# Pool side of the convolution buffers, the placement of the last modulation column work, and the interleaving of filler units in the mLSTM state loop

A Trainium2 kernel in Tile, reviewed for correctness before it was run.

## The reference

~~~python
import jax, jax.numpy as jnp
from jax import lax
import numpy as np
D_MODEL = 1024
BATCH = 1
SEQ = 1024
DEPTH = 2
GRID_W = 64
CTX_LEN = 256
N_MIXERS = 2
D_FF = 4 * D_MODEL
CONV_W = 3
ML_HEADS = 8
ML_DV = D_MODEL // ML_HEADS
ML_DQK = ML_DV // 2
ML_QK_COLS = 2 * ML_HEADS * ML_DQK
ML_QKV_COLS = ML_QK_COLS + ML_HEADS * ML_DV
ML_PROJ_COLS = ML_QKV_COLS + ML_HEADS * ML_DV
ML_CHUNK = 128
EPS = 1e-6
N_CONV_LAYERS = (DEPTH + N_MIXERS - 1) // N_MIXERS
N_MLSTM_LAYERS = DEPTH // N_MIXERS
kernel_name = 'hybrid_shortconv_mlstm_dit'
def _rmsnorm(x, w):
    x32 = x.astype(jnp.float32)
    y = x32 * lax.rsqrt(jnp.mean(x32 * x32, axis=-1, keepdims=True) + EPS)
    return y.astype(x.dtype) * w
def _modulate(h, shift, scale):
    return h * (1 + scale) + shift
def _dwconv_centred(u, w, axis):
    n = u.shape[axis]
    half = CONV_W // 2
    pad = [(0, 0)] * u.ndim
    pad[axis] = (half, CONV_W - 1 - half)
    up = jnp.pad(u, pad)
    out = w[0] * lax.slice_in_dim(up, 0, n, axis=axis)
    for j in range(1, CONV_W):
        out = out + w[j] * lax.slice_in_dim(up, j, j + n, axis=axis)
    return out
def _short_conv_mixer(h, w_in, conv_w, w_out, rows):
    bsz, t_len, d = h.shape
    b_gate, c_gate, u = jnp.split(h @ w_in, 3, axis=-1)
    u = c_gate * u
    if rows is None:
        y = _dwconv_centred(u, conv_w, axis=1)
    else:
        y = _dwconv_centred(u.reshape(bsz, rows, GRID_W, d), conv_w, axis=2).reshape(bsz, t_len, d)
    return (b_gate * y) @ w_out
def _sqrelu_mlp(h, w1, w2):
    return jnp.square(jax.nn.relu(h @ w1)) @ w2
def _mlstm_inputs(h, w_qkvo, w_if, b_if, with_o):
    bsz, t_len, _ = h.shape
    p = h @ (w_qkvo if with_o else w_qkvo[:, :ML_QKV_COLS])
    q = p[..., :ML_HEADS * ML_DQK]
    k = p[..., ML_HEADS * ML_DQK:ML_QK_COLS]
    v = p[..., ML_QK_COLS:ML_QKV_COLS]
    o = p[..., ML_QKV_COLS:] if with_o else None
    def heads(a, dh):
        return a.reshape(bsz, t_len, ML_HEADS, dh).transpose(0, 2, 1, 3).astype(jnp.float32)
    q = heads(q, ML_DQK) * (ML_DQK ** -0.5)
    k = heads(k, ML_DQK)
    v = heads(v, ML_DV)
    g = (jnp.einsum('btd,rdg->rbgt', h, w_if) + b_if[:, None, :, None]).astype(jnp.float32)
    ig = g[:, :, :ML_HEADS]
    lf = jax.nn.log_sigmoid(g[:, :, ML_HEADS:])
    return q, k, v, o, ig, lf
def _mlstm_scan(q, k, v, ig, lf, state, with_output):
    bsz, nh, t_len, _ = q.shape
    dv = v.shape[-1]
    nc = t_len // ML_CHUNK
    def chunks(a):
        a = a.reshape(a.shape[:2] + (nc, ML_CHUNK) + a.shape[3:])
        return jnp.moveaxis(a, 2, 0)
    xs = (chunks(q), chunks(k), chunks(v), chunks(ig), chunks(lf))
    tri = jnp.tril(jnp.ones((ML_CHUNK, ML_CHUNK), dtype=bool))
    def body(carry, inp):
        c_mat, n_vec, m = carry
        qc, kc, vc, ic, fc = inp
        b = jnp.cumsum(fc, axis=-1)
        out = None
        if with_output:
            logd = b[..., :, None] - b[..., None, :] + ic[..., None, :]
            logd = jnp.where(tri, logd, -jnp.inf)
            inter = b + m[..., None]
            m_t = jnp.maximum(inter, jnp.max(logd, axis=-1))
            s = jnp.einsum('bhtd,bhsd->bhts', qc, kc) * jnp.exp(logd - m_t[..., None])
            w_inter = jnp.exp(inter - m_t)
            num = jnp.einsum('bhts,bhsv->bhtv', s, vc) + w_inter[..., None] * jnp.einsum('bhtd,bhdv->bhtv', qc, c_mat)
            den = jnp.sum(s, axis=-1) + w_inter * jnp.einsum('bhtd,bhd->bht', qc, n_vec)
            out = num / jnp.maximum(jnp.abs(den), jnp.exp(-m_t))[..., None]
        b_last = b[..., -1]
        dec = b_last[..., None] - b + ic
        m_new = jnp.maximum(b_last + m, jnp.max(dec, axis=-1))
        wk = jnp.exp(dec - m_new[..., None])
        a = jnp.exp(b_last + m - m_new)
        c_new = a[..., None, None] * c_mat + jnp.einsum('bhsd,bhsv->bhdv', kc * wk[..., None], vc)
        n_new = a[..., None] * n_vec + jnp.einsum('bhs,bhsd->bhd', wk, kc)
        return (c_new, n_new, m_new), out
    state, hs = lax.scan(body, state, xs)
    if with_output:
        hs = jnp.moveaxis(hs, 0, 2).reshape(bsz, nh, t_len, dv)
    return hs, state
def _mlstm_readout(h, o, norm_w, w_out):
    bsz, nh, t_len, dv = h.shape
    h = h.transpose(0, 2, 1, 3)
    h = h * lax.rsqrt(jnp.mean(h * h, axis=-1, keepdims=True) + EPS)
    h = h.reshape(bsz, t_len, nh * dv).astype(o.dtype) * norm_w
    return (jax.nn.sigmoid(o) * h) @ w_out
def _mlstm_mixer(hx, hc, w_qkvo, w_if, b_if, norm_w, w_out, ctx_out):
    qx, kx, vx, ox, igx, lfx = _mlstm_inputs(hx, w_qkvo, w_if, b_if, True)
    qc, kc, vc, oc, igc, lfc = _mlstm_inputs(hc, w_qkvo, w_if, b_if, ctx_out)
    bsz = hx.shape[0]
    zero = (jnp.zeros((bsz, ML_HEADS, ML_DQK, ML_DV), jnp.float32),
            jnp.zeros((bsz, ML_HEADS, ML_DQK), jnp.float32),
            jnp.zeros((bsz, ML_HEADS), jnp.float32))
    hx_sum = 0.0
    hc_sum = 0.0
    for r in range(2):
        if r == 0:
            flip = lambda a: a
        else:
            flip = lambda a: jnp.flip(a, axis=2)
        hc_r, st = _mlstm_scan(flip(qc), flip(kc), flip(vc), flip(igc[r]), flip(lfc[r]), zero, ctx_out)
        hx_r, _ = _mlstm_scan(flip(qx), flip(kx), flip(vx), flip(igx[r]), flip(lfx[r]), st, True)
        hx_sum = hx_sum + flip(hx_r)
        if ctx_out:
            hc_sum = hc_sum + flip(hc_r)
    yx = _mlstm_readout(hx_sum, ox, norm_w, w_out)
    yc = _mlstm_readout(hc_sum, oc, norm_w, w_out) if ctx_out else None
    return yx, yc
def setup_inputs(seed: int = 0) -> dict:
    key = jax.random.key(seed)
    ks = jax.random.split(key, 20)
    f32 = jnp.float32
    def nrm(k, shape, fan_in):
        return jax.random.normal(k, shape, f32) * (fan_in ** -0.5)
    x = jax.random.normal(ks[0], (BATCH, SEQ, D_MODEL), f32)
    c = jax.random.normal(ks[1], (BATCH, D_MODEL), f32)
    ctx = jax.random.normal(ks[2], (BATCH, CTX_LEN, D_MODEL), f32)
    c_ctx = jax.random.normal(ks[3], (D_MODEL,), f32)
    norm_w = 1.0 + 0.02 * jax.random.normal(ks[4], (DEPTH, 4, D_MODEL), f32)
    mod_w = nrm(ks[5], (DEPTH, D_MODEL, 6 * D_MODEL), D_MODEL)
    mod_b = 0.01 * jax.random.normal(ks[6], (DEPTH, 6 * D_MODEL), f32)
    mlp_w1 = nrm(ks[7], (DEPTH, D_MODEL, D_FF), D_MODEL)
    mlp_w2 = nrm(ks[8], (DEPTH, D_FF, D_MODEL), D_FF)
    conv_w_in = nrm(ks[9], (N_CONV_LAYERS, D_MODEL, 3 * D_MODEL), D_MODEL)
    conv_w = nrm(ks[10], (N_CONV_LAYERS, CONV_W, D_MODEL), CONV_W)
    conv_w_out = nrm(ks[11], (N_CONV_LAYERS, D_MODEL, D_MODEL), D_MODEL)
    ml_w_qkvo = nrm(ks[12], (N_MLSTM_LAYERS, D_MODEL, ML_PROJ_COLS), D_MODEL)
    ml_w_if = nrm(ks[13], (N_MLSTM_LAYERS, 2, D_MODEL, 2 * ML_HEADS), D_MODEL)
    ig_b = 0.1 * jax.random.normal(ks[14], (N_MLSTM_LAYERS, 2, ML_HEADS), f32)
    fg_b = jnp.linspace(3.0, 6.0, ML_HEADS, dtype=f32) + 0.1 * jax.random.normal(ks[15], (N_MLSTM_LAYERS, 2, ML_HEADS), f32)
    ml_b_if = jnp.concatenate([ig_b, fg_b], axis=-1)
    ml_norm_w = 1.0 + 0.02 * jax.random.normal(ks[16], (N_MLSTM_LAYERS, ML_HEADS * ML_DV), f32)
    ml_w_out = nrm(ks[17], (N_MLSTM_LAYERS, ML_HEADS * ML_DV, D_MODEL), ML_HEADS * ML_DV)
    return {'x': x, 'c': c, 'ctx': ctx, 'c_ctx': c_ctx, 'norm_w': norm_w, 'mod_w': mod_w, 'mod_b': mod_b,
            'mlp_w1': mlp_w1, 'mlp_w2': mlp_w2, 'conv_w_in': conv_w_in, 'conv_w': conv_w,
            'conv_w_out': conv_w_out, 'ml_w_qkvo': ml_w_qkvo, 'ml_w_if': ml_w_if, 'ml_b_if': ml_b_if,
            'ml_norm_w': ml_norm_w, 'ml_w_out': ml_w_out}
def reference(x, c, ctx, c_ctx, norm_w, mod_w, mod_b, mlp_w1, mlp_w2, conv_w_in, conv_w, conv_w_out,
              ml_w_qkvo, ml_w_if, ml_b_if, ml_norm_w, ml_w_out):
    rows = x.shape[1] // GRID_W
    silu_c = jax.nn.silu(c)[:, None, :]
    silu_cc = jax.nn.silu(c_ctx)
    cx = ctx
    for i in range(DEPTH):
        last = i == DEPTH - 1
        kind = i % N_MIXERS
        j = i // N_MIXERS
        nw = norm_w[i]
        mx = jnp.split(silu_c @ mod_w[i] + mod_b[i], 6, axis=-1)
        hx = _modulate(_rmsnorm(x, nw[0]), mx[0], mx[1])
        need_ctx = (not last) or kind == 1
        if need_ctx:
            mc = jnp.split(silu_cc @ mod_w[i] + mod_b[i], 6, axis=-1)
            hc = _modulate(_rmsnorm(cx, nw[0]), mc[0], mc[1])
        if kind == 0:
            yx = _short_conv_mixer(hx, conv_w_in[j], conv_w[j], conv_w_out[j], rows)
            yc = _short_conv_mixer(hc, conv_w_in[j], conv_w[j], conv_w_out[j], None) if not last else None
        else:
            yx, yc = _mlstm_mixer(hx, hc, ml_w_qkvo[j], ml_w_if[j], ml_b_if[j], ml_norm_w[j], ml_w_out[j],
                                  not last)
        x = x + mx[2] * _rmsnorm(yx, nw[1])
        x = x + mx[5] * _rmsnorm(_sqrelu_mlp(_modulate(_rmsnorm(x, nw[2]), mx[3], mx[4]), mlp_w1[i], mlp_w2[i]), nw[3])
        if not last:
            cx = cx + mc[2] * _rmsnorm(yc, nw[1])
            cx = cx + mc[5] * _rmsnorm(_sqrelu_mlp(_modulate(_rmsnorm(cx, nw[2]), mc[3], mc[4]), mlp_w1[i], mlp_w2[i]), nw[3])
    return x
_drawn_inputs = setup_inputs
def setup_inputs(seed=0):
    import zlib
    import numpy as np
    out = dict(_drawn_inputs(seed))
    spreads = {}
    factors = {}
    for name, (base, spread) in spreads.items():
        noise = np.random.default_rng([zlib.crc32(name.encode()), seed]).standard_normal(out[name].shape)
        drawn = base * np.exp(spread * noise) if base else spread * noise
        out[name] = __import__('jax').numpy.asarray(drawn.astype(out[name].dtype))
    for name, factor in factors.items():
        out[name] = (out[name] * factor).astype(out[name].dtype)
    return out
~~~

## The kernel before

This version passed the check below.

Parts that the change does not touch are left out, as marked.

~~~python
from contextlib import ExitStack
import concourse.bass as bass
import concourse.tile as tile
from concourse import mybir
from concourse.masks import make_identity
from concourse._compat import with_exitstack
F32 = mybir.dt.float32
F32R = mybir.dt.float32r
AF = mybir.ActivationFunctionType
ALU = mybir.AluOpType
PSUM = bass.MemoryType.PSUM
P = 128
D = 1024
KD = D // P
CTX = 256
SEQ = 1024
TOK = CTX + SEQ
NT = TOK // P
NCT = CTX // P
DFF = 4096
EPS = 1e-6
HEADS = 8
PASSES = ((0, 0), (0, 1), (1, 0))
C_NORM = 0
C_MODB = 64
C_CONV = 160
C_MLN = 184
C_C = 192
C_GB = 208
N_COLS = 209
# ... lines 31 to 50 left out
):
    nc = tc.nc
    pool = lambda name, **kw: tc.tile_pool(name=name, reuse_waits="tile", **kw)
    cpool = ctx.enter_context(pool("const", bufs=1))
    ident = cpool.tile([P, P], F32, name="ident")
    make_identity(nc, ident)
    cols = cpool.tile([P, N_COLS], F32, name="cols")
    nc.sync.dma_start(cols, cols_in)
    sel = cpool.tile([4, 2], F32, name="sel")
    nc.vector.tensor_add(sel, ident[0:4, 0:4:2], ident[0:4, 1:4:2])
    mhalf = cpool.tile([P, 8], F32, name="mhalf")
    nc.gpsimd.memset(mhalf, -0.5)
    AB = cpool.tile([P, 2, 2, 2, 2, 8], F32, name="AB")
    hold = {}
    def new_hT(es):
        hold["hT"] = es.enter_context(pool("hT", bufs=1, side="right")).tile([P, KD, 2, TOK], F32R, name="hT")
# ... lines 67 to 74 left out
    ad_d = tc.dram_tile([2, HEADS, NT], F32, name="ad_d")
    rawp = ctx.enter_context(pool("raw", bufs=3))
    ringA = ctx.enter_context(pool("ringA", bufs=1))
    small = ctx.enter_context(pool("small", bufs=4))
    acc = ctx.enter_context(pool("acc", bufs=6, space=PSUM))
    tp = ctx.enter_context(pool("tp", bufs=2, space=PSUM))
    NA = 8
    ring = {"n": 0, "slots": []}
# ... lines 83 to 85 left out
    def slot(shape):
        pl, i = ring["slots"][ring["n"] % len(ring["slots"])]
        ring["n"] += 1
        return pl.tile(shape, F32R, tag=f"w{i}", name=f"w{i}")
    latest = {}
    def behind(es, *instructions):
        for i in instructions:
            es.enter_context(tc.issue_after(i.ins))
    def split(src, n):
        w = [slot([P, n]) for _ in range(2)]
# ... lines 96 to 98 left out
    def load_w(src, rp=rawp):
        n = src.shape[-1]
        raw = rp.tile([P, 1024], F32, tag="raw", name="raw")[:, 0:n]
        nc.sync.dma_start(raw, src)
        return split(raw, n)
    def piece(src):
# ... lines 105 to 107 left out
        return w
    def mm_feat(ps, w, t0, n):
        for k in range(KD):
            for i, (a, b) in enumerate(PASSES):
                nc.tensor.matmul(
                    ps,
                    w[a][:, k * P : (k + 1) * P],
                    hold["hT"][:, k, b, t0 : t0 + n],
                    start=(k == 0 and i == 0),
                    stop=(k == KD - 1 and i == 2),
                )
    sig = small.tile([P, 16], F32, tag="sig", name="sig", bufs=1)
    nc.scalar.activation(sig, cols[:, C_C : C_C + 16], AF.Sigmoid)
    sil = cpool.tile([P, 16], F32, name="sil")
    nc.vector.tensor_mul(sil, sig, cols[:, C_C : C_C + 16])
    c4 = cpool.tile([P, KD, 4], F32R, name="c4")
    sil4 = cpool.tile([P, KD, 4], F32, name="sil4")
    nc.gpsimd.memset(sil4, 0.0)
    DIRECT = (0, 1, 2, 3)
# ... lines 127 to 131 left out
    def mod_cols(l, p, src, nv, tp):
# ... lines 133 to 140 left out
        cc = small.tile([P, 2, 8], F32, tag="cc", name="cc", bufs=2)
# ... lines 142 to 145 left out
        g = small.tile([P, 2, 8], F32, tag="cc", name="g", bufs=2)
        nc.vector.tensor_mul(g[:, 0:nv], cc[:, 0:nv], nw)
        pt = tp.tile([P, 512], F32, tag="tp", name="pg")
        nc.tensor.transpose(pt[0 : 8 * nv, 0:P], g[:, 0:nv].rearrange("p v k -> p (v k)"), ident)
        gr = small.tile([16, P], F32, tag="gr", name="gr", bufs=1)
        nc.scalar.copy(gr[0 : 8 * nv], pt[0 : 8 * nv, 0:P])
        nc.sync.dma_start(gate_d[l, n, 0:nv].rearrange("v (k c) -> (v k) c", c=P), gr[0 : 8 * nv])
    def mod_chunk(kk, tp, P0, rps):
        srcs = [mod0[kk, :, h * 1024 : (h + 1) * 1024] for h in range(2)]
        ps = tp.tile([P, 512], F32, tag="tp", name="mod")
        if kk in DIRECT:
            ws = [rps[h].tile([P, 1024], F32, tag="raw", name="raw") for h in range(2)]
# ... lines 158 to 172 left out
        row = P0.tile([4, 256], F32, tag="row", name="row")
# ... lines 174 to 181 left out
        cc = small.tile([P, 2], F32, tag="cc0", name="cc0", bufs=2)
        nc.vector.tensor_add(cc, ps[:, 258:260], mb(1))
        nc.vector.scalar_tensor_tensor(AB[:, 0, 0, 0, :, kk], cc, 1.0, nw, ALU.add, ALU.mult)
    def mod_dve(l, p, tp, MD, T):
        nv = 2 if l == 0 or p < 2 else 1
        ac = []
        mc = small.tile([P, 2, 8], F32, tag="mc", name="mc", bufs=2)
        def rows(k):
            if k == 0:
                ac.extend(MD.tile([P, D], F32, tag=f"macc{v}", name="macc") for v in range(nv))
            raw = T.tile([P, D], F32, tag="tmp", name="mraw", bufs=3)
# ... lines 193 to 199 left out
        def column(v):
            for h in range(2):
                pt = tp.tile([P, 512], F32, tag="tp", name="pm")
# ... lines 203 to 213 left out
    def rstd_of(ss, n, scale=1.0 / D):
        r = small.tile([P, 8], F32, tag="rstd", name="rstd", bufs=8)
# ... lines 216 to 218 left out
    def unit(xt, xn, jk):
        ss = small.tile([P, 1], F32, tag="ss", name="ss")
# ... lines 221 to 223 left out
    def pre_norm(xts, xns, junk, t, l, n, T, tp):
# ... lines 225 to 227 left out
        W = nt * P
# ... lines 229 to 231 left out
        def rest(tp=tp, tag="tp"):
            for k0 in range(0, KD, per):
                pt = tp.tile([P, 512], F32, tag=tag, name="pt")
                val = T.tile([P, per, W], F32, tag="val", name="val")
# ... lines 236 to 251 left out
    def post_norm(ys, xsrc, G, T, tt):
        xt = T.tile([P, D], F32, tag="xt", name="xt")
        nc.sync.dma_start(xt, xsrc)
        ss = small.tile([P, 2], F32, tag="ss2", name="ss2")
        for h in range(2):
            nc.scalar.activation(tt[:, h * 512 : (h + 1) * 512], ys[h], AF.Square, accum_out=ss[:, h : h + 1])
        s1 = small.tile([P, 1], F32, tag="ss", name="s1")
# ... lines 259 to 265 left out
    class Gates:
        def __init__(self, T, l, n):
            self.T, self.l, self.n, self.v = T, l, n, None
        def __call__(self, t):
            v = 1 if t < NCT else 0
            if v != self.v:
                self.v = v
                self.G = self.T.tile([P, D], F32, tag="G", name="G", bufs=1)
                nc.sync.dma_start(self.G, gate_d[self.l, self.n, v].partition_broadcast(P))
            return self.G
    PIECE = {1: 0, 2: 1, 4: 2, 5: 3, 6: 4, 7: 5, 3: 6}
# ... lines 277 to 281 left out
    def pre_norm2(xns, t, l, tp):
        v = 1 if t < NCT else 0
        def rest(A, c0, pl, tag, m):
            for k0 in range(0, 4, m):
                val, S = [pl.tile([P, 4, m, P], F32, tag=tag, name=nm, bufs=4 if l and m == 1 else 3) for nm in ("val2", "S2")]
                for kk in range(m):
                    pt = tp.tile([P, 512], F32, tag="tp", name="pt2")
# ... lines 289 to 308 left out
    def out_proj(l, zsrc, held, wsrc, tiles, xsrc, xdst, T, X, Z, acc, tp, G, A, early):
        ws = [load_w(wsrc[k * P : (k + 1) * P, :]) for k in range(3)]
        later, xns, left = None, [], []
        for t in tiles:
            zs = Z.tile([P, 2, KD, P], F32R, tag="zs", name="zs")
            last = held(t)
            nz = KD - len(last)
            zt = (Z if l else rawp).tile([P, nz * P if l else 1024], F32, tag="zt" if l else "raw", name="zt")
# ... lines 317 to 325 left out
            ps = [acc.tile([P, 512], F32, tag="acc", name=f"op{h}") for h in range(2)]
            for k in range(KD):
                for h in range(2):
                    for i, (a, b) in enumerate(PASSES):
                        nc.tensor.matmul(
                            ps[h],
                            zs[:, a, k, :],
                            ws[k][b][:, h * 512 : (h + 1) * 512],
                            start=(k == 0 and i == 0),
                            stop=(k == KD - 1 and i == 2),
                        )
            if later is not None:
                later()
            tt = X.tile([P, D], F32, tag="xn", name="tt", bufs=4)
# ... lines 340 to 342 left out
            ss = small.tile([P, 1], F32, tag="ss", name="ss")
# ... lines 344 to 356 left out
    NQ = DFF // P // 2
    def up_weights(l, q, M=None):
        raw = []
        for j in range(2):
            r = rawp.tile([P, 1024], F32, tag="raw", name="raw")
# ... lines 362 to 364 left out
        if M is None:
            tw = rawp.tile([P, 1024], F32, tag="raw", name="tw0")
            t2, t3 = tw[:, 0:512], tw[:, 512:1024]
        else:
            t2, t3 = [M.tile([P, 512], F32, tag="tw", name="tw", bufs=2) for _ in range(2)]
# ... lines 370 to 381 left out
    def up_group(l, q, w, A, n, c0, tiles, acc):
        def prod(ps, i, first):
            for k in range(4):
                for j, (a, b) in enumerate(PASSES):
                    nc.tensor.matmul(
                        ps if len(A.shape) == 5 else ps.rearrange("p (g c) -> p g c", g=2),
                        w[i][:, a, k * P : (k + 1) * P],
                        A[:, PIECE[i], b, k, :] if len(A.shape) == 5 else A[:, :, PIECE[i], b, k, :],
                        start=(first and k == 0 and j == 0),
                        stop=(k == 3 and j == 2),
                        skip_group_check=not first,
                    )
        bank = lambda nm: acc.tile([P, 512], F32, tag="acc", name=nm)[:, 0:n]
        st, u2, sa, sb = tiles(n)
        r11, r12, r22, c21 = [sa[:, i] for i in range(3)] + [sb[:, 2]]
        X, Y, Z, W = bank("psX"), bank("psY"), bank("psZ"), bank("psW")
# ... lines 398 to 427 left out
    def one_tile(pl):
        def tiles(n):
            st = pl.tile([P, 7, n], F32, tag="st7", name="st7", bufs=1)
            return st, st[:, 6], st[:, 0:3], st[:, 3:7]
        return tiles
    def three_tiles(pl):
        def tiles(n):
            u2 = pl.tile([P, 512], F32, tag="u2", name="u2s")[:, 0:n]
            sa = pl.tile([P, 3, 512], F32, tag="sa", name="sa")[:, :, 0:n]
            sb = pl.tile([P, 4, 512], F32, tag="sb", name="sb")[:, :, 0:n]
            return None, u2, sa, sb
        return tiles
    def down_sums(l, k, M):
        r = []
        for j in range(2):
            r.append(M.tile([P, 1024], F32, tag=f"rw{j}", name="rw", bufs=1))
            nc.sync.dma_start(r[j], w2[l, (2 * k + j) * P : (2 * k + j + 1) * P, :])
        (b11, b12), (b21, b22) = [(x[:, 0:512], x[:, 512:1024]) for x in r]
        t3 = M.tile([P, 512], F32, tag="tw", name="t3", bufs=2)
# ... lines 447 to 454 left out
    def mlp_up(l, A0, A1, both, sX, left, S1, acc):
# ... lines 456 to 461 left out
        up_group(l, 1, w, A0, n0, 0, one_tile(S1), acc)
        sX.close()
        with pool("M", bufs=1, side="right") as M:
            tiles = one_tile(M) if both is None else three_tiles(M)
            up_group(l, 1, w, A1, n1, n0, tiles, acc)
# ... lines 467 to 480 left out
    def mlp_down(l, pairs, xsrc, finish, T, H, Y, acc, G):
        NP = len(pairs)
        quarter = lambda nm: Y.tile([P, NP, 512], F32, name=nm)
        p1, u2, u4, c22 = quarter("p1"), quarter("u2"), quarter("u4"), quarter("c22")
        def w_piece(i, k):
            row = lambda j: w2[l, (2 * k + j) * P : (2 * k + j + 1) * P, :]
            src = {1: row(0)[:, 0:512], 2: row(1)[:, 0:512], 3: row(1)[:, 512:1024]}
            r = rawp.tile([P, 1024], F32, tag="raw", name="raw2")[:, 0:512]
            nc.sync.dma_start(r, src[i] if i in src else t_d[l, k, :, {4: 0, 6: 1, 5: 2, 7: 3}[i]])
            return piece(r)
        def h_piece(src, shape):
            n = shape[0] * (shape[1] if len(shape) > 1 else 1)
            r = H.tile([P, NP * P], F32, tag="hr", name="hr", bufs=3)[:, 0:n]
            h = H.tile([P, 2, NP * P], F32R, tag="hp", name="hp", bufs=4)[:, :, 0:n]
# ... lines 495 to 499 left out
        def mm(ps, h, o, w, first, last):
            for j, (a, b) in enumerate(PASSES):
                nc.tensor.matmul(
                    ps, h[:, a, o : o + P], w[:, b], start=(first and j == 0), stop=(last and j == 2)
                )
        add = nc.vector.tensor_add
        def evict(i, p, ps):
# ... lines 507 to 515 left out
            elif i == 4:
                add(u2[:, p], ps, u2[:, p])
                todo.append(lambda: done(pairs[p][1], [u2[:, p], c22[:, p]]))
            elif i == 2:
                add(p1[:, p], ps, p1[:, p])
            else:
                add(u4[:, p], ps, u4[:, p])
                todo.append(lambda: done(pairs[p][0], [p1[:, p], u4[:, p]]))
        def done(t, ys):
            tt = T.tile([P, D], F32, tag="tmp", name="tt")
            xt = post_norm(ys, xsrc(t), G(t), T, tt)
            nxt = finish(t, xt, tt)
            if nxt is not None:
                rests.append(nxt)
        def step():
            if rests:
                rests.pop(0)()
            elif todo:
                todo.pop(0)()
        todo, rests = [], []
        for i in (1, 6, 5, 7, 4, 2, 3):
            ps = [acc.tile([P, 512], F32, tag="acc", name="psd") for _ in pairs]
            full = NQ // 2 if i == 3 else NQ
            for k in range(full):
# ... lines 540 to 543 left out
                if k % 3 != 2:
                    step()
            if full < NQ:
                ws = [w_piece(i, k) for k in range(full, NQ)]
                for p in range(NP):
# ... lines 549 to 553 left out
                    evict(i, p, ps[p])
                    if p and l:
                        step()
                        step()
                    elif p:
                        if todo:
                            todo.pop(0)()
                        if len(rests) > 1:
                            rests.pop(0)()
            else:
                for p in range(NP):
                    evict(i, p, ps[p])
        while todo:
            todo.pop(0)()
        return rests
    class Spread:
        def __init__(self, units, steps):
            self.units, self.n, self.steps, self.done, self.i = units, len(units), steps, 0, 0
        def __call__(self):
            self.i += 1
            while self.done * self.steps < self.i * self.n and self.done < self.n:
                self.units[self.done]()
                self.done += 1
    class Parts:
        def __init__(self, flat):
            self.flat, self.end, self.at, self.n = flat, 0, {}, {}
        def tile(self, shape, dtype, tag=None, name=None):
            size, bufs = 1, 2 if tag in ("zs", "zt") else 1
            for s in shape[1:]:
                size *= s
            if tag not in self.at:
                self.at[tag], self.n[tag] = self.end, 0
                self.end += size * bufs
            o = self.at[tag] + self.n[tag] % bufs * size
            self.n[tag] += 1
            t = self.flat[:, o : o + size]
            if dtype != F32R:
                t = t.bitcast(dtype)
            if len(shape) == 4:
                t = t.rearrange("p (a k c) -> p a k c", a=shape[1], k=shape[2])
            return t
    def tok(a):
        return lambda t: a[t * P : (t + 1) * P, :]
    def src0(t):
        return cx[t * P : (t + 1) * P, :] if t < NCT else x[(t - NCT) * P : (t - NCT + 1) * P, :]
    GROUPS = ((0, 256), (256, 512), (768, 512))
    all_tiles = list(range(NT))
    x_tiles = all_tiles[NCT:]
    sT = ExitStack()
    new_hT(sT)
    T = sT.enter_context(pool("T0", bufs=2, side="right"))
    with ExitStack() as s0:
        sB = ExitStack()
        ringB = sB.enter_context(pool("ringB", bufs=1))
        set_ring(ringB, 8)
        zlast = sB.enter_context(pool("zlast", bufs=1)).tile([P, TOK], F32, name="zlast")
        sC = ExitStack()
        C = sC.enter_context(pool("conv", bufs=2))
        def conv_c(psc, n):
            c = C.tile([P, 512], F32, tag="c", name="c")
            nc.scalar.copy(c[:, 0:n], psc[:, 0:n])
            return c
        def conv_y(psu, c, m, t0, n):
            cw = [cols[:, C_CONV + j * 8 + m : C_CONV + j * 8 + m + 1] for j in range(3)]
            u = C.tile([P, 512], F32, tag="u", name="u", bufs=1)
            nc.vector.tensor_mul(u[:, 0:n], psu[:, 0:n], c[:, 0:n])
            y = C.tile([P, 512], F32, tag="y", name="y")
            row = CTX if t0 == 0 else 64
            ur = u[:, 0:n].rearrange("p (r w) -> p r w", w=row)
            yr = y[:, 0:n].rearrange("p (r w) -> p r w", w=row)
            nc.scalar.activation(y[:, 0:n], u[:, 0:n], AF.Identity, scale=cw[1])
            nc.vector.scalar_tensor_tensor(
                yr[:, :, 1:row], ur[:, :, 0 : row - 1], cw[0], yr[:, :, 1:row], ALU.mult, ALU.add
            )
            nc.vector.scalar_tensor_tensor(
                yr[:, :, 0 : row - 1], ur[:, :, 1:row], cw[2], yr[:, :, 0 : row - 1], ALU.mult, ALU.add
            )
            return y
        def conv_z(psb, y, m, t0, n):
            z = zlast[:, t0 : t0 + n] if m == KD - 1 else C.tile([P, 512], F32, tag="z", name="z")[:, 0:n]
            nc.vector.tensor_mul(z, psb[:, 0:n], y[:, 0:n])
            if m < KD - 1:
                nc.sync.dma_start(zd[m, :, t0 : t0 + n], z)
        def conv_mm(w, t0, n, name):
            ps = acc.tile([P, 512], F32, tag="acc", name=name)
            mm_feat(ps[:, 0:n], w, t0, n)
            return ps
        with pool("P0", bufs=2) as P0:
            junk = P0.tile([P, D], mybir.dt.bfloat16, tag="junk", name="junk", bufs=1)
            xt0 = []
            def fetch(tiles):
                for t in tiles:
                    tag, bufs = (("xt", 2), ("xt", 2), ("tmp", 3), ("tmp", 3), ("tmp", 3), ("G", 1))[t % 6]
                    xt = T.tile([P, D], F32, tag=tag, name="xt0", bufs=bufs)
                    nc.sync.dma_start(xt, src0(t))
                    xt0.append(xt)
            def modulated(kk):
                pt = tp.tile([P, 512], F32, tag="tp", name="pt0")
                for t in range(4):
                    nc.tensor.transpose(pt[:, t * P : (t + 1) * P], xt0[t][:, kk * P : (kk + 1) * P], ident)
                val = T.tile([P, 512], F32, tag="val", name="val0")
# ... lines 655 to 666 left out
            ps0 = [[acc.tile([P, 512], F32, tag="acc", name=f"ps0{g}{i}") for i in range(3)] for g in range(2)]
            def conv_k(k):
                for g in range(2):
                    for j in range(3):
                        for i, (a, b) in enumerate(PASSES):
                            nc.tensor.matmul(
                                ps0[g][j][:, 0:256],
                                ws[j][a][:, k * P : (k + 1) * P],
                                hold["hT"][:, k, b, g * 256 : (g + 1) * 256],
                                start=(k == 0 and i == 0),
                                stop=(k == KD - 1 and i == 2),
                            )
            slots = ring["slots"]
# ... lines 680 to 688 left out
                    ring["n"] = n
                elif kk == 5:
                    fetch((4, 5))
                if kk == 1:
                    for t in range(4):
                        unit(xt0[t], xt0[t], junk)
                if kk > 1:
                    if kk == 2:
                        modulated(0)
                        modulated(1)
                    modulated(kk)
                if kk == 5:
                    for k in range(kk):
                        conv_k(k)
                if kk > 5:
                    conv_k(kk - 1)
            ring["slots"], ring["n"] = slots, 6
            conv_k(KD - 1)
            for g in range(2):
                c = conv_c(ps0[g][0], 256)
                y = conv_y(ps0[g][1], c, 0, g * 256, 256)
                conv_z(ps0[g][2], y, 0, g * 256, 256)
            for t in range(4, NT, 2):
                if t > 4:
                    fetch((t, t + 1))
                pre_norm(xt0[t : t + 2], xt0[t : t + 2], [junk, junk], t, 0, 0, T, tp)()
                c = conv_c(conv_mm(ws[0], t * P, 256, "psc"), 256)
                y = conv_y(conv_mm(ws[1], t * P, 256, "psu"), c, 0, t * P, 256)
                conv_z(conv_mm(ws[2], t * P, 256, "psb"), y, 0, t * P, 256)
        with pool("MD", bufs=2) as MD:
            units, due = [], []
            for l, p in ((0, 2), (1, 2), (0, 3), (1, 3), (0, 4), (1, 4), (0, 5), (1, 5), (1, 0), (1, 1)):
                steps, columns = mod_dve(l, p, tp, MD, T)
                units += steps[0:4] + due + steps[4:]
                due = columns
            tick = Spread(units, 9 * (KD - 1) - 4)
            for m in range(1, KD):
                ws = [load_w(cin[part * KD + m]) for part in (1, 2, 0)]
                for t0, n in GROUPS:
                    c = conv_c(conv_mm(ws[0], t0, n, "psc"), n)
                    tick()
                    y = conv_y(conv_mm(ws[1], t0, n, "psu"), c, m, t0, n)
                    tick()
                    conv_z(conv_mm(ws[2], t0, n, "psb"), y, m, t0, n)
                    tick()
            for f in due:
                f()
        sT.close()
        sC.close()
        sA = ExitStack()
        A0 = sA.enter_context(pool("A0", bufs=1, side="right")).tile([P, 7, 2, 4, 384], F32R, name="A0")
        sX, sT = ExitStack(), ExitStack()
        X = sX.enter_context(pool("X", bufs=2, side="right"))
        T = sT.enter_context(pool("T", bufs=3, side="right"))
        with pool("Z", bufs=2) as Z:
            left = out_proj(
                0, lambda t: zd[0 : KD - 1, :, t * P : (t + 1) * P].rearrange("k p t -> p k t"),
                lambda t: [zlast[:, t * P : (t + 1) * P]], cout,
                all_tiles, src0, tok(xd[0]), T, X, Z, acc, tp, Gates(T, 0, 0), A0, 3,
            )
        sB.close()
        sT.close()
        set_ring()
        with pool("S1", bufs=1) as S1, pool("A1", bufs=1) as pA1:
            A1 = pA1.tile([P, 7, 2, 4, 256], F32R, name="A1")
            mlp_up(0, A0, A1, None, sX, left, S1, acc)
        sA.close()
    sH, sT = ExitStack(), ExitStack()
    new_hT(sH)
    T = sT.enter_context(pool("T1", bufs=2, side="right"))
    with pool("Y", bufs=1) as Y, pool("H", bufs=1) as H:
        def finish(t, xt, tt):
            if t >= NCT:
                nc.sync.dma_start(tok(xd[1])(t), xt)
            return pre_norm([xt], [tt], [tt], t, 1, 0, T, tp)
        pend = mlp_down(
            0, [(t, t + 1) for t in range(0, NT, 2)], tok(xd[0]), finish, T, H, Y, acc, Gates(T, 0, 1)
        )
    set_ring(None, 0, ring["n"])
    PG = ((0, 256), (256, 384), (640, 384), (1024, 256))
    R = 40
    HP = 1500
    f0, f1 = slice(0, 8), slice(32, 40)
    ch = lambda t: t.rearrange("r (c s) -> r c s", s=P)
    sG = ExitStack()
    sgp = sG.enter_context(pool("sg", bufs=2))
    with ExitStack() as s1:
        K1 = s1.enter_context(pool("K1", bufs=1))
        pr = s1.enter_context(pool("pair", bufs=2))
        acol = K1.tile([P, 8, 2, 8], F32, name="acol")
        wkcol = K1.tile([P, NT, 2, 8], F32, name="wkcol")
        flcol = K1.tile([P, 8, 2, 8], F32, name="flcol")
        adb = K1.tile([P, HEADS, NT], F32, name="adb")
        mask = K1.tile([P, 2, P], F32, name="mask")
        lower, upper = slice(0, 64), slice(64, P)
        qz = K1.tile([P, 2, SEQ], F32, name="qz")
# ... lines 785 to 787 left out
        NEG = -1e30
        nc.gpsimd.affine_select(mask[:, 0], mask[:, 0], pattern=[[1, P]], compare_op=ALU.is_ge, fill=NEG, base=0, channel_multiplier=-1)
        nc.gpsimd.affine_select(mask[:, 1], mask[:, 1], pattern=[[-1, P]], compare_op=ALU.is_ge, fill=NEG, base=0, channel_multiplier=1)
        zall = pr.tile([P, TOK], F32, tag="V", name="zall")
        gcol = pr.tile([P, NT, 4, 32], F32, tag="kT", name="gcol")
        nc.gpsimd.memset(gcol, 0.0)
        GP = 288
        def gate_rows():
            for i in range(0, NT, 4):
                n = min(4, NT - i)
                pt = acc.tile([P, 512], F32, tag="acc", name="ptz")
# ... lines 799 to 805 left out
        class Pair:
            def __init__(self, j):
                self.j = j
                self.kT = pr.tile([P, TOK], F32, tag="kT", name="kT")
# ... lines 810 to 812 left out
            def load_v(self):
                j = self.j
                self.V = pr.tile([P, NT, 2, 129], F32, tag="V", name="V")
                nc.gpsimd.memset(self.V[:, :, :, 128:129], 1.0)
                self.g, self.per = (GP, 3) if j == 0 else (256, 4)
                with ExitStack() as es:
                    es.enter_context(tc.high_priority(offset=HP if j == 0 else 0))
                    if j == 0:
                        behind(es, *self.w_done)
# ... lines 822 to 824 left out
            def k(self, groups, ps_pool=tp, tag="tp"):
                def unit(t0, n):
                    ps = ps_pool.tile([P, 512], F32, tag=tag, name="psk")
                    mm_feat(ps[:, 0:n], self.w, t0, n)
                    self.k_done = nc.scalar.copy(self.kT[:, t0 : t0 + n], ps[:, 0:n])
                return [lambda g=g: unit(*g) for g in groups]
            def v(self, tiles):
                def unit(t):
                    ps = tp.tile([P, 512], F32, tag="tp", name="psv")
                    for k in range(KD):
                        for i, (a_, b_) in enumerate(PASSES):
                            nc.tensor.matmul(
                                ps[:, 0 : self.g],
                                hold["hT"][:, k, a_, t * P : (t + 1) * P],
                                self.wv[k // self.per][b_][:, k % self.per * self.g : (k % self.per + 1) * self.g],
                                start=(k == 0 and i == 0),
                                stop=(k == KD - 1 and i == 2),
                            )
                    nc.scalar.copy(self.V[:, t, :, 0:128], ps[:, 0:256].rearrange("p (h v) -> p h v", h=2))
# ... lines 844 to 846 left out
            def q(self):
                w = {}
                def unit(t0, n):
                    if not w:
                        w[0] = load_w(wq[self.j])
                    ps = tp.tile([P, 512], F32, tag="tp", name="psq")
                    mm_feat(ps[:, 0:n], w[0], t0, n)
                    for hh, r in enumerate((lower, upper)):
                        nc.scalar.activation(
                            qz[r, hh, t0 - CTX : t0 - CTX + n], ps[r, 0:n], AF.Identity, scale=0.125
                        )
                return [lambda g=g: unit(*g) for g in XG]
        def run(units):
            for u in units:
                u()
        class OutGate:
            def __init__(self, h):
                self.h, self.done = h, False
            def load(self):
                self.w = load_w(wo[self.h])
            def units(self):
                if self.done:
                    return []
                self.done = True
                return [lambda i=i: self.unit(i) for i in range(4)]
            def unit(self, i):
                if i == 0:
                    if self.h:
                        self.load()
                    self.sg = sgp.tile([P, SEQ], F32, tag="sg", name="sg")
                if i % 2 == 0:
                    self.ps = tp.tile([P, 512], F32, tag="tp", name="pso")
                t0 = CTX + i // 2 * 512
                for k in range(i % 2 * 4, i % 2 * 4 + 4):
                    for n, (a, b) in enumerate(PASSES):
                        nc.tensor.matmul(
                            self.ps,
                            self.w[a][:, k * P : (k + 1) * P],
                            hold["hT"][:, k, b, t0 : t0 + 512],
                            start=(k == 0 and n == 0),
                            stop=(k == KD - 1 and n == 2),
                        )
                if i % 2:
                    nc.scalar.activation(self.sg[:, t0 - CTX : t0 - CTX + 512], self.ps, AF.Sigmoid)
        XG = ((256, 512), (768, 512))
        pair = Pair(0)
# ... lines 893 to 899 left out
        run(pair.k(PG[2:]))
        sT.close()
        with pool("gates", bufs=1, side="right") as gp:
            lf = gp.tile([R, TOK], F32, name="lf")
            nc.sync.dma_start(lf, zall[64 : 64 + R])
            l1 = gp.tile([R, TOK], F32, name="l1")
# ... lines 906 to 913 left out
            gates[0].load()
            run(nxt.k(GROUPS))
            msk = gp.tile([R, TOK], F32, name="msk")
            nc.gpsimd.memset(msk, 1.0)
            nc.gpsimd.memset(msk[0:8, 0::P], 0.0)
            nc.gpsimd.memset(msk[32:40, P - 1 :: P], 0.0)
            b = gp.tile([R, TOK], F32, name="b")
            m = gp.tile([R, TOK], F32, name="m")
# ... lines 922 to 932 left out
            a = gp.tile([R, TOK], F32, name="a")
            nc.vector.tensor_sub(a, zall[0:R], b)
            M_ = gp.tile([R, TOK], F32, name="M_")
            nc.vector.tensor_sub(M_, m, b)
            ml = gp.tile([R, NT], F32, name="ml")
            mp = gp.tile([R, NT], F32, name="mp")
            ad = gp.tile([R, NT], F32, name="ad")
            adst = gp.tile([R, NT], F32, name="adst")
# ... lines 941 to 962 left out
            nc.vector.tensor_scalar(M_, M_, -1.0, None, ALU.mult)
            for d, f in ((0, f0), (1, f1)):
                nc.sync.dma_start(ad_d[d], adst[f])
                nc.sync.dma_start(adb[d * 64 : d * 64 + 64], ad_d[d].partition_broadcast(64))
                nc.sync.dma_start(nm_d[d], M_[f, CTX:])
                nc.sync.dma_start(w_d[d], wi[f])
            run(gates[0].units())
            nxt.load_v()
            for src, dst, c0 in ((wkr, wkcol, 0), (a, acol, NCT), (m, flcol, NCT)):
                pt = acc.tile([P, 512], F32, tag="acc", name="ptg")
                for c in range(c0, NT):
                    nc.tensor.transpose(
                        pt[:, (c - c0) * R : (c - c0 + 1) * R], src[:, c * P : (c + 1) * P], ident[0:R, 0:R]
                    )
                pv = pt[:, 0 : (NT - c0) * R].rearrange("p (c r) -> p c r", r=R)
                for d in range(2):
                    nc.vector.tensor_copy(dst[:, :, d], pv[:, :, 32 * d : 32 * d + 8])
        hp = s1.enter_context(pool("head", bufs=2, side="right"))
        sts = [hp.tile([P, NT, 2, 129], F32, name=f"st{i}", bufs=1) for i in range(2)]
        for t in sts:
            nc.gpsimd.memset(t[upper, :, 0], 0.0)
            nc.gpsimd.memset(t[lower, :, 1], 0.0)
        def states(pair, step):
            j = pair.j
            def keys(c):
                pk = acc.tile([P, 512], F32, tag="acc", name="pk")
                nc.tensor.transpose(pk[:, 0:P], pair.kT[:, c * P : (c + 1) * P], ident)
                kk = hp.tile([P, 2, 2, 64], F32, tag="kk", name="kk")
                for hh in range(2):
                    nc.vector.tensor_mul(
                        kk[:, hh],
                        pk[:, hh * 64 : hh * 64 + 64].unsqueeze(1).broadcast_to([P, 2, 64]),
                        wkcol[:, c, :, 2 * j + hh].unsqueeze(2).broadcast_to([P, 2, 64]),
                    )
                return pk, kk
            nxt_ = keys(0)
            for c in range(NT):
                pk, kk = nxt_
                if c + 1 < NT:
                    nxt_ = keys(c + 1)
                sb = 1 - c if c < NCT else NT + 1 - c
                step()
                for hh in range(2):
                    o = 128 + hh * 129
                    nc.tensor.matmul(
                        pk[:, o : o + 129], kk[:, hh].rearrange("p d q -> p (d q)"), pair.V[:, c, hh],
                        start=True, stop=True,
                    )
                    nc.scalar.copy(sts[hh][lower, c, 0], pk[lower, o : o + 129])
                    nc.vector.tensor_copy(sts[hh][upper, sb, 1], pk[upper, o : o + 129])
            for hh in range(2):
                h = 2 * j + hh
                for s_ in range(1, NT - 1):
                    nc.vector.scalar_tensor_tensor(
                        sts[hh][:, s_], sts[hh][:, s_ - 1], adb[:, h, s_ : s_ + 1], sts[hh][:, s_], ALU.mult, ALU.add
                    )
        class Head:
            def __init__(self, pair, hh):
                self.pair, self.hh, self.h = pair, hh, 2 * pair.j + hh
                self.qw = hp.tile([P, SEQ], F32, tag="qw", name="qw")
                for d, r in enumerate((lower, upper)):
                    nc.sync.dma_start(self.qw[r], w_d[d, self.h].partition_broadcast(64))
                self.rows, self.gate = {}, gates[self.h]
            def begin(self):
                pair, hh = self.pair, self.hh
                for r in (lower, upper):
                    nc.vector.tensor_mul(self.qw[r], self.qw[r], qz[hh * 64 : hh * 64 + 64, hh])
                self.ssq = small.tile([P, 8], F32, tag="ssq", name="ssq", bufs=4)
            def fetch(self, c):
                row = hp.tile([P, 2, P], F32, tag="row", name="row", bufs=3)
                nc.sync.dma_start(row, nm_d[:, self.h, c * P : (c + 1) * P].partition_broadcast(P))
                self.rows[c] = row
            def front(self, c):
                h = self.h
                Dc = hp.tile([P, 2, P], F32, tag="pm", name="pm", bufs=3)
                nc.vector.tensor_add(Dc, self.rows[c], mask)
                for d in range(2):
                    nc.scalar.activation(Dc[:, d], Dc[:, d], AF.Exp, bias=acol[:, c, d, h : h + 1])
                po = acc.tile([P, 512], F32, tag="acc", name="po")
# ... lines 1042 to 1048 left out
            def back(self, c, po, pm):
                if c == 0:
                    self.hb = hp.tile([P, 8, P], F32, tag="hb", name="hb")
# ... lines 1052 to 1059 left out
                dn = small.tile([P, 2], F32, tag="dn", name="dn")
# ... lines 1061 to 1063 left out
                h1 = hp.tile([P, P], F32, tag="h1", name="h1")
# ... lines 1065 to 1067 left out
            def out_gate(self):
                return self.gate.units()
            def read_out(self):
                hb, sg, h = self.hb, self.gate.sg, self.h
# ... lines 1072 to 1076 left out
                for i in range(2):
                    pt = acc.tile([P, 512], F32, tag="acc", name="pth")
# ... lines 1079 to 1084 left out
                if h < HEADS - 2:
                    nc.sync.dma_start(gd[h], sg)
        def attend(pair, heads, step):
            items = [(h, c) for h in heads for c in range(8)]
            for h in heads:
                h.begin()
            nxt_ = heads[0].front(0)
            for i, (hd, c) in enumerate(items):
# ... lines 1093 to 1095 left out
                if i + 1 < len(items):
                    nxt_ = items[i + 1][0].front(items[i + 1][1])
                step()
                hd.back(c, *cur)
        NPR = HEADS // 2
        rest = lambda heads: [u for hd in heads for u in hd.out_gate() + [hd.read_out]]
        heads, old = [], []
        for j in range(NPR):
# ... lines 1104 to 1109 left out
            if j == 0:
                units = nxt.v(all_tiles) + nxt.q()
                states(pair, Spread(units[0:3], NT))
                units = units[3:]
            else:
                states(pair, Spread(rest(old if j < NPR - 1 else old[0:1]), NT))
                if j < NPR - 1:
                    nxt = Pair(j + 1)
                    nxt.load_v()
                    units = nxt.k(GROUPS) + nxt.v(all_tiles) + nxt.q()
            last = []
            if j == NPR - 1:
                last = heads[1].out_gate()
                units = rest(old[1:2]) + rest(heads[0:1]) + last[0:2]
            attend(pair, heads, Spread(units, 16))
        run(last[2:])
        heads[1].read_out()
        sgs = [hd.gate.sg for hd in heads]
    sH.close()
    sA, sX, sT = ExitStack(), ExitStack(), ExitStack()
    A = sA.enter_context(pool("A2", bufs=1, side="right")).tile([P, 2, 7, 2, 4, 256], F32R, name="A2")
    X = sX.enter_context(pool("X2", bufs=2, side="right"))
    T = sT.enter_context(pool("T2", bufs=3, side="right"))
# ... lines 1133 to 1138 left out
    )
    sG.close()
    sT.close()
    set_ring()
    with pool("S3", bufs=1) as S1:
        mlp_up(1, A[:, 0], A[:, 1], A, sX, left, S1, acc)
    sA.close()
    with pool("T3", bufs=2, side="right") as T, pool("H2", bufs=1) as H, pool("Y2", bufs=1) as Y:
        def finish2(t, xt, tt):
            for h in range(2):
# ... lines 1149 to 1196 left out
def kernel(**inputs):
# ... lines 1198 to 1204 left out
    for name, a in lay_out(inputs).items():
        a = _np.ascontiguousarray(a)
        arrays[f"in_{name}_dram"] = a
        args[name] = nc.dram_tensor(f"in_{name}_dram", a.shape, _mybir.dt.from_np(a.dtype), kind="ExternalInput").ap()
    out = nc.dram_tensor("out_0_dram", (SEQ, D), F32, kind="ExternalOutput").ap()
# ... lines 1210 to 1214 left out
~~~

## The change

The convolution pool moves to the right side of SBUF, so it is stacked over the hidden-state and temporary pools and closed before them. The modulation rows and columns are packed into slightly fewer ticks of the layer-0 convolution loop, and the last piece's column work is issued inside the loop's tail instead of after it. In the state loop, the filler work now runs ahead of the first key transpose and directly behind each prefetch, so the tensor engine has work while the scaled keys are formed.

~~~diff
--- before.py
+++ after.py
@@ -607,9 +607,9 @@
         ringB = sB.enter_context(pool("ringB", bufs=1))
         set_ring(ringB, 8)
         zlast = sB.enter_context(pool("zlast", bufs=1)).tile([P, TOK], F32, name="zlast")
         sC = ExitStack()
-        C = sC.enter_context(pool("conv", bufs=2))
+        C = sC.enter_context(pool("conv", bufs=2, side="right"))
         def conv_c(psc, n):
             c = C.tile([P, 512], F32, tag="c", name="c")
             nc.scalar.copy(c[:, 0:n], psc[:, 0:n])
             return c
@@ -720,9 +720,9 @@
             for l, p in ((0, 2), (1, 2), (0, 3), (1, 3), (0, 4), (1, 4), (0, 5), (1, 5), (1, 0), (1, 1)):
                 steps, columns = mod_dve(l, p, tp, MD, T)
                 units += steps[0:4] + due + steps[4:]
                 due = columns
-            tick = Spread(units, 9 * (KD - 1) - 4)
+            tick = Spread(units, 9 * (KD - 1) - 7)
             for m in range(1, KD):
                 ws = [load_w(cin[part * KD + m]) for part in (1, 2, 0)]
                 for t0, n in GROUPS:
                     c = conv_c(conv_mm(ws[0], t0, n, "psc"), n)
@@ -730,12 +730,12 @@
                     y = conv_y(conv_mm(ws[1], t0, n, "psu"), c, m, t0, n)
                     tick()
                     conv_z(conv_mm(ws[2], t0, n, "psb"), y, m, t0, n)
                     tick()
-            for f in due:
-                f()
+                    if due and tick.done == tick.n and (m, t0) == (KD - 1, GROUPS[-1][0]):
+                        due.pop(0)()
+        sC.close()
         sT.close()
-        sC.close()
         sA = ExitStack()
         A0 = sA.enter_context(pool("A0", bufs=1, side="right")).tile([P, 7, 2, 4, 384], F32R, name="A0")
         sX, sT = ExitStack(), ExitStack()
         X = sX.enter_context(pool("X", bufs=2, side="right"))
@@ -994,15 +994,16 @@
                         pk[:, hh * 64 : hh * 64 + 64].unsqueeze(1).broadcast_to([P, 2, 64]),
                         wkcol[:, c, :, 2 * j + hh].unsqueeze(2).broadcast_to([P, 2, 64]),
                     )
                 return pk, kk
+            step()
             nxt_ = keys(0)
             for c in range(NT):
                 pk, kk = nxt_
                 if c + 1 < NT:
                     nxt_ = keys(c + 1)
+                    step()
                 sb = 1 - c if c < NCT else NT + 1 - c
-                step()
                 for hh in range(2):
                     o = 128 + hh * 129
                     nc.tensor.matmul(
                         pk[:, o : o + 129], kk[:, hh].rearrange("p d q -> p (d q)"), pair.V[:, c, hh],
~~~

## The check

The check is the build for the chip, then a run in the instruction-level simulator with its race detector on. The run must end, and the outputs must be finite and agree with the reference within bounds. The ways it can end:

A. it passes
B. a data race: two accesses to the same memory (SBUF, PSUM or DRAM) that nothing orders, a PSUM bank conflict among them
C. a semaphore race: a wait that different increments can meet, or an increment or clear that is not ordered with a wait and can change what the wait sees
D. deadlock or hang: instructions wait on each other for ever, whether the build finds the cycle, the simulator stops, or the run times out
E. NaN or inf turns up in an output or on the way
F. wrong values: finite, but they differ from the reference by more than the check allows
G. a read of memory that was never written or still holds another tile's data, or an access out of bounds
H. the build refuses the kernel: no space, an operand or instruction that the hardware rules do not allow, or a check of the builder such as low-precision accumulation
I. the chip stops the program with an error

## The review, before the run

**Pool move.** `C` now opens on the right after `hT` and `T0`. `sC.close()` comes before `sT.close()`, so the right stack unwinds in last-in, first-out order. `c`, `y` and `z` take two 2 KiB slots each and `u` takes one, 14 KiB in all. `conv` is live alongside `T0`, `hT`, `P0` and `MD` exactly as before, so the left-plus-right peak is unchanged. `MD` starts lower on the left, and `T` can land on old `conv` bytes. Tile orders those reuses. Safe.

**State loop.** Before, `step()` ran `NT` = 10 times. Now it runs once before `keys(0)` and once for each `c + 1 < NT`, which is 1 + 9 = 10. `Spread(..., NT)` still drains all its units. At a step at most two `pk` banks are held out of `acc`'s six, as before, and none at the first step. Except for `old[1]` in the last pair, whose `read_out` runs inside `attend` as before, `read_out` of the old heads still finishes before `attend` makes new `hb` tiles. Safe.

**Tick arithmetic.** The loop gives 7 × 3 × 3 = 63 ticks. `Spread(units, 9 * (KD - 1) - 7)` uses 56, so `tick.done == tick.n` holds from tick 56. That tick falls in the first group of m = 7, whose groups end at ticks 57, 60 and 63. Every entry of `units` runs.

**Last `due` list (least trusted).** `due` after the construction loop holds the columns of the last piece, `(1, 1)`. They are not in `units`, because each piece's columns are inserted only in the next piece's steps. The old code emptied the list with `for f in due: f()`. The new code has

`if due and tick.done == tick.n and (m, t0) == (KD - 1, GROUPS[-1][0]): due.pop(0)()`

- The pair `(7, 768)` occurs once in the whole nest.
- The statement is an `if`, not a `while`, so exactly one entry is run. Nothing drains the rest afterwards.
- For l = 1, p = 1, `nv = 2 if l == 0 or p < 2 else 1` gives 2, and the helper is `column(v)`. The return line is hidden, but a list named `columns` over a per-`v` helper should have at least two entries, possibly a third that calls `mod_cols`.
- The new step count also fits several pops. Finishing by tick 56 leaves all three group ends of m = 7 free, which is pointless if only the last one may pop.
- With a single entry, the new statement would sit exactly where the old loop ran and gain nothing.

**Consequence.** `mod_cols` takes `nv` and works on both vectors at once (`cc[:, 0:nv]`), so it must follow the last column. If that column is dropped, the layer-1 scale for the first norm is never put into `AB`. By the pattern `AB[:, 0, 0, 0, :, kk]` in `mod_chunk`, the missing part is `AB[:, 1, 0, 0]`.

`AB` is a `cpool` tile with one buffer, and no memset is shown for it. It is allocated at the start and lives throughout, so no earlier tile left finite bytes there. The simulator therefore holds NaN in it. `pre_norm([xt], [tt], [tt], t, 1, 0, T, tp)` in the layer-0 `finish` reads it for every token tile. NaN then enters `hT`, and all layer-1 projections with it.

No semaphore or slot is left waiting: the skipped work only reads `macc` and writes `mc`, so no deadlock follows. No race is added. Finite wrong values are unlikely because the missing operand has no old contents.

The remaining doubt is the hidden return of `mod_dve`: one combined closure would make the change harmless. A second doubt is whether the tool names the unwritten read or the NaN it yields. Since unwritten memory is NaN-filled, the non-finite value is the likelier report.

Chances: A 0.14, B 0.01, C 0.01, D 0.02, E 0.43, F 0.03, G 0.32, H 0.03, I 0.01.

Forecast: E

## The result

The version read memory that it had not written, or went out of bounds.

~~~text
RuntimeError: Attempt to read data for sbuf tensor AB_69 (id: 10) accessed memory that's uninitialized
~~~

## The repair

A later version passed the same check. Against the failing version:

~~~diff
--- before.py
+++ after.py
@@ -725,20 +725,20 @@
             for m in range(1, KD):
                 ws = [load_w(cin[part * KD + m]) for part in (1, 2, 0)]
                 for t0, n in GROUPS:
                     c = conv_c(conv_mm(ws[0], t0, n, "psc"), n)
                     tick()
                     y = conv_y(conv_mm(ws[1], t0, n, "psu"), c, m, t0, n)
                     tick()
                     conv_z(conv_mm(ws[2], t0, n, "psb"), y, m, t0, n)
                     tick()
-                    if due and tick.done == tick.n and (m, t0) == (KD - 1, GROUPS[-1][0]):
-                        due.pop(0)()
+            for f in due:
+                f()
         sC.close()
         sT.close()
         sA = ExitStack()
         A0 = sA.enter_context(pool("A0", bufs=1, side="right")).tile([P, 7, 2, 4, 384], F32R, name="A0")
         sX, sT = ExitStack(), ExitStack()
         X = sX.enter_context(pool("X", bufs=2, side="right"))
         T = sT.enter_context(pool("T", bufs=3, side="right"))
         with pool("Z", bufs=2) as Z:
             left = out_proj(
~~~

## Why

**The fault.** The last modulation piece leaves its column closures in `due`, and the new code runs only one of them:

`if due and tick.done == tick.n and (m, t0) == (KD - 1, GROUPS[-1][0]):`
`    due.pop(0)()`

**Why the list is not empty.** In the construction loop, `units += steps[0:4] + due + steps[4:]` places each piece's columns among the next piece's steps, and then `due = columns` keeps the new ones. The last pair is `(1, 1)`. No later piece follows, so its columns never enter `units`, and whatever follows the loop must run them. The earlier code did so with `for f in due:`.

**Why exactly one entry runs.**
- `m` goes over `range(1, KD)`, 7 trips. Each has 3 groups with 3 `tick()` calls, 63 in all.
- `Spread(units, 9 * (KD - 1) - 7)` has 56 steps, so `tick.done == tick.n` holds from tick 56.
- The test stands after the third tick of a group. In the trip m = 7 it is reached after ticks 57, 60 and 63.
- `(m, t0) == (KD - 1, GROUPS[-1][0])` is `(7, 768)`, which occurs only after tick 63. The `if` is true once and pops one closure, and nothing drains the rest.

**From there to the message.** `mod_dve` sets `nv` to 2 for `(1, 1)` and defines `column(v)`, so more than one closure is natural. Among the closures left behind is the work that completes this piece's entry in `AB`. `mod_chunk` writes the layer-0 counterpart as `AB[:, 0, 0, 0, :, kk]`, so by the shape `[P, 2, 2, 2, 2, 8]` the missing entry is most likely `AB[:, 1, 0, 0]`.

`AB` comes from `cpool` with `bufs=1`, is made once, and no printed line writes its layer-1 part. Its likely first reader is `pre_norm([xt], [tt], [tt], t, 1, 0, T, tp)` in the layer-0 `finish`. The simulator stopped at a read of the unwritten part: "Attempt to read data for sbuf tensor AB_69 (id: 10) accessed memory that's uninitialized".

**The repair.** It deletes the `if` and the `pop` and restores `for f in due:` / `f()` after the loop. Every remaining closure then runs before `sC.close()` and before any layer-1 read of `AB`. This cures the fault, because the values are computed; nothing is memset to quiet the checker.

The two versions also settle the length of `due`. With one entry, the pop after tick 63 and the restored loop would issue the same work at the same place. One failed and the other passed, so `due` had at least two entries.

**What has nothing to do with it.** The repaired version keeps `side="right"` on the `conv` pool, the order `sC.close()` then `sT.close()`, the step count `9 * (KD - 1) - 7`, and the moved `step()` calls in `states`. It passes, so none of these caused the failure.

**Not settled.** The return line of `mod_dve` and the bodies of `column`, `mod_cols` and `pre_norm` are left out. The exact number of closures, the exact slice of `AB`, and the instruction that read it are therefore inferred. Widening the condition to pop at every group end of m = 7 would allow three pops; whether that drains the list is not run.

## On a chip

Yes, it would do harm: the skipped closures are never issued, so layer 1 would be modulated with whatever bytes lie in that part of `AB`, and the output would very likely be wrong, probably without an error. This rests on the code; nothing shown says what unwritten SBUF holds on the chip.

## The review in hindsight

The review named the cause and the tensor but chose the wrong letter, E instead of G. The step that found the cause was "The statement is an `if`, not a `while`, so exactly one entry is run. Nothing drains the rest afterwards." The tick count of 56 out of 63 and the remark that the last columns are in no `units` list support it.

The step that went wrong was "Since unwritten memory is NaN-filled, the non-finite value is the likelier report." The review named this as a doubt and gave G 0.32, but took it as likelier, without a ground for it, that the read would be let through and only its result flagged. The review's own facts pointed the other way: `AB` has one buffer, no fill, and its missing part is never written, so the first instruction to touch it is already a read of unwritten memory. That event comes before any NaN can be computed from it.

One smaller flaw is "the skipped work only reads `macc` and writes `mc`", which contradicts the review's own finding that the skipped work should write `AB`.

## What to carry to other kernels

When a drain loop is replaced by a conditional pop inside a loop nest, count how often the condition is true over all trips and compare that with the length of the list. An `if` on a pair of loop values that occurs once in the nest runs at most one entry, and unless later code drains the list, what remains is work that is silently never issued. Then follow the tile which that work should have written: if it is allocated once, in memory that held no earlier tile, and nothing else writes that part, the first read of that part is a read of unwritten memory, and in the run above the simulator reported that read itself.
